# A change to a kernel

A Trainium2 kernel in raw Bass. Each change is traced through the code before it is run; then its result is given, and at the end why.

## The inputs

From the reference program:

~~~python
D_MODEL = 2048
BATCH = 1
SEQ = 256
DEPTH = 1
A_HEADS = 16
A_KV_HEADS = 4
A_HEAD_DIM = 64
A_GROUP = A_HEADS // A_KV_HEADS
WINDOW = 128
A_BLOCK = 128
A_Q_WIDTH = A_HEADS * A_HEAD_DIM
A_KV_WIDTH = A_KV_HEADS * A_HEAD_DIM
N_BUCKETS = 32
MAX_DISTANCE = 128
B_HEADS = 4
B_KEY_DIM = 128
B_VAL_DIM = 256
B_QK_WIDTH = B_HEADS * B_KEY_DIM
B_V_WIDTH = B_HEADS * B_VAL_DIM
B_GATE_RANK = 16
B_GATE_TAU = 16.0
B_CHUNK = 64
D_FF = -(-(8 * D_MODEL) // (3 * 256)) * 256
EPS = 1e-6
NEG_INF = -1e30
IN_SPLITS = (A_Q_WIDTH, A_KV_WIDTH, A_KV_WIDTH,
             B_QK_WIDTH, B_QK_WIDTH, B_V_WIDTH, B_GATE_RANK, B_V_WIDTH,
             D_MODEL, D_MODEL)
IN_WIDTH = sum(IN_SPLITS)
CHUNK = 64
Q_BLOCK = 128
ROPE_THETA = 500000.0
N_MEM = 256
MLA_HEADS = 8
MLA_NOPE = 128
MLA_ROPE = 64
MLA_V = 128
MLA_Q_LORA = 512
MLA_KV_LORA = 256
DSA_HEADS = 8
DSA_HEAD_DIM = 128
DSA_ROT = DSA_HEAD_DIM // 4
IDX_HEADS = 16
IDX_DIM = 64
IDX_ROT = IDX_DIM // 4
TOPK_MAX = 256
X_HEADS = 4
def setup_inputs(seed=0):
    out = dict(first_inputs(seed))
    for name, value in second_inputs(seed + 1).items():
        if name != "x":
            out[name + "_2"] = value
    return out
def setup_inputs(seed=0):
    import zlib
    import numpy as np
    out = dict(_drawn_inputs(seed))
    spreads = {}
    factors = {'sinks': 4.952,
     'gla_norm_g': 3.458,
     'g_cq_2': 8.0,
     'g_ckv_2': 8.0,
     'g_cross_2': 8.0,
     'g_mem_2': 8.0,
     'g_mlp_2': 9.563,
     'g_final_2': 7.934}
    for name, (base, spread) in spreads.items():
        noise = np.random.default_rng([zlib.crc32(name.encode()), seed]).standard_normal(out[name].shape)
        drawn = base * np.exp(spread * noise) if base else spread * noise
        out[name] = __import__('jax').numpy.asarray(drawn.astype(out[name].dtype))
    for name, factor in factors.items():
        out[name] = (out[name] * factor).astype(out[name].dtype)
    return out
~~~

## The kernel

This version passes the check below. Parts that the changes do not touch are left out, as marked.

~~~python
from contextlib import ExitStack
import numpy as np
import concourse.bass as bass
from concourse import mybir
F32 = mybir.dt.float32
F32R = mybir.dt.float32r
I32 = mybir.dt.int32
ALU = mybir.AluOpType
ACT = mybir.ActivationFunctionType
X = mybir.AxisListType.X
P = 128
SEQ, D = 256, 2048
NT = SEQ // P
DC = D // P
# ... lines 15 to 22 left out
G_HEADS, G_KEY, G_VAL, G_RANK, CHUNK = 4, 128, 256, 16, 64
MID = P // 2
M_HEADS, M_NOPE, M_ROPE, M_VAL = 8, 128, 64, 128
S_HEADS, S_DIM, S_ROT = 8, 128, 32
# ... lines 27 to 32 left out
C_HEADS, C_DIM = 4, 128
# ... lines 34 to 37 left out
NEAR, FAR, START, EARLY = "near", "far", "start", "early"
def sevens(n, plans, home=NEAR, ring=((), ()), sums="pool", lhs="hT", by="pool"):
    return dict(n=n, plans=plans, home=home, ring=ring, sums=sums, lhs=lhs, by=by)
# ... lines 41 to 44 left out
SIG_B = sevens((3,), ("0011S01S01S01",), home=EARLY, ring=((0, 1, 2),), sums="dve", lhs="xT", by="dve")
# ... lines 46 to 65 left out
IN1_OBG = IN1_GLOW + G_RANK
IN1_GA = IN1_OBG + G_HEADS * G_VAL
IN1_GB = IN1_GA + D
# ... lines 69 to 76 left out
def constants():
# ... lines 78 to 86 left out
    half = M_ROPE // 2
# ... lines 88 to 99 left out
TRANSPOSES = {
# ... lines 101 to 149 left out
def attention_slots(kind):
    a, n = GROUP0[kind], NGROUPS[kind]
    slots = []
# ... lines 153 to 162 left out
def make_block(w, k0, kc, c0, n, lhs, l0, evac, arg=0, needs=(), turn=0):
    return dict(w=w, k0=k0, kc=kc, c0=c0, n=n, lhs=lhs, l0=l0, evac=evac, arg=arg, needs=needs, norm=NORM_OF.get(w), ahead=0, turn=turn,
                own=False)
# ... lines 166 to 170 left out
def block_pair(w, k0, kc, c0, needs, turn, plan, group, between={}, to=None):
    what, arg = to or ("add", c0)
    b = [make_block(w, k0, kc, c0 + 512 * j, 512, group["lhs"], 0, what, arg + 512 * j, needs, turn) for j in range(2)]
    if to:
        for x in b:
            x["own"] = True
    plain = [k for k in range(kc // CK) if not 1 <= k <= group["n"]]
    k, q, out, part, tiles = [0, 0], 0, [], 0, 0
    for x in plan:
        if x == "S":
            assert min(k) >= 1 and max(k) < len(plain)
            at = [n for n, y in enumerate(out) if y[0] in ("tile", "seven")]
            out[at[-1]:at[-1]] = [("half", h, q, group) for h in range(2)]
            i = at[-2] + (out[at[-2]][0] == "seven")
            out[i:i] = [("summed", sum(y[0] == "tile" for y in out[i:]), q, group)]
            out.append(("seven", b[0], b[1], q, group))
            q += 1
            continue
        j = int(x)
        out.append(("tile", dict(b[1], ahead=1) if j and k[0] < len(plain) else b[j], plain[k[j]]))
        k[j] += 1
        out += between.get(tiles, ())
        tiles += 1
        if q == group["n"] and part < 4:
            out.append(("shared_to", b[0], b[1], group) if to else ("shared", c0, part, group))
            part += 4 if to else 1
        if k[j] == len(plain):
            out.append(("evac", b[j], (0, 1)))
    assert k == [len(plain)] * 2 and q == group["n"], (plan, k, q)
    return out, [("shared", c0, p, group) for p in range(part, 4)]
def both(name):
    return [("T", name, t) for t in range(NT)]
def weave(dense, slots, every):
    out, slots, n, given = [], list(slots), 0, 0
    for s in dense:
        out.append(s)
        if s[0] == "tile":
            n += 1
            if n >= every * (given + 1) and slots:
                out += slots.pop(0)
                given += 1
    for s in slots:
        out += s
    return out
def tile_apart(s):
    return [("part", s[1], s[2], t) for t in range(NT)]
def weave_before_lower(dense, slots):
    out, slots = [], list(slots)
# ... lines 219 to 246 left out
    return dict(n=plan["n"][half], summed=max(plan["n"]), l0=first, home=plan["home"], ring=plan["ring"][half], sums=plan["sums"],
                lhs=plan["lhs"], by=plan["by"], clear=None)
# ... lines 249 to 252 left out
def schedule():
    S = []
    w = lambda c0, n, evac, arg=0, needs=(): block_steps("w_in", 0, DC, c0, n, "xT", 0, evac, arg, needs)
    T = lambda j, t: ("T", f"x{j}", t)
    ssq = lambda n, j: [("ssq", n, j, t) for t in range(NT)]
    roots = lambda n: [("rstd", n, t) for t in range(NT)]
    first = w(0, 512, "qkva", 0, {0: "x0a", 1: "x0b", 2: "x1", 4: "x2", 6: "x3"})
    part = lambda k, t: ("part", first[0][1], k, t)
    S += [("warm", 0), ("gain_T",), T("0a", 0), ("lead",), ("warm", 1), T("0a", 1), ("lead",), part(0, 0), part(0, 1)]
    S += [T("0b", 0), T("0b", 1), ("lead",), part(1, 0), T(1, 0), part(1, 1), T(1, 1), ("lead",)]
    S += [part(2, 0), T(2, 0), part(2, 1), T(2, 1), ("lead",), ("lead",)]
    g = group_of(QKV, 0, 0, DC)
    S += weave(first[3:], [[T(3, 0)] + ssq(1, 0), [T(3, 1)] + ssq(1, 1), ssq(1, 2), ssq(1, 3) + roots(1), [("h_sums", g, 0)]], 1)
# ... lines 266 to 276 stand in the diff
              [("gate_decay",)], both("gq"), [("gate_keys",)], both("gk")]
    slots += [[("state", h)] for h in (0, 2)]
    slots += [[("gla_att", t), ("gla_gain", t)] for t in range(NT)]
    slots += [[("gla_out", 0, 0)], [("gla_out", 0, 2)], [("gla_squares", 0), ("gla_out", 1, 0)], [("gla_root", 0), ("gla_out", 1, 2)]]
# ... lines 281 to 292 stand in the diff
        S += weave(block_steps("w_proj_b", 0, 8, 512 * j, 512, "yT", 8, "merge", 512 * j, ("yb0", "yb1") if not j else ()),
                   [[("h_sums", g[0], 0)] if j == 3 else [], both(f"merged{j - 1}")] if j else [], 1)
    S += [("load_x",), ("gain", 2)]
    merged = tuple(f"merged{j}" for j in range(4))
    one, rest = block_pair("w_out", 0, DC, 0, merged, 0, OUT["plans"][0], g[0], {0: [("h_split", g[0])], 3: both("merged3")})
    two, more = block_pair("w_out", 0, DC, 1024, (), 0, OUT["plans"][1], g[1],
                           {0: rest[:1], 1: rest[1:], 6: pieces_of_norm(2, 0), 8: pieces_of_norm(2, 1), 9: both("u0"), 11: both("u1")})
    assert not more
    S += one + two + pieces_of_norm(2, 2) + pieces_of_norm(2, 3)
    def down(w, k0, turn, units, more, *last):
        needs = (None,) * (6 - len(last)) + last
        g = [group_of(DOWN, half, turn, 24) for half in range(2)]
        one, rest = block_pair(w, k0, 24, 0, needs, turn, DOWN["plans"][0], g[0], {4 - i: both(x) for i, x in enumerate(last[::-1])})
# ... lines 306 to 324 left out
    dense = []
# ... lines 326 to 329 left out
    dense = []
# ... lines 331 to 338 left out
    slots = [[], [], []] + [both(f"iq{j}") for j in range(2)] + [both("ik")]
# ... lines 340 to 345 left out
    dense = []
    for j in range(4):
        dense += block_steps("w_out_2", 0, 8, 512 * j, 512, "xT", 0, "add", 512 * j, () if j else ("a0", "a1"))
    slots = [both("sq0") + both("sk0")] + [both("sq1") + both("sk1")] + attention_slots("S") + [both("s0"), both("s1")]
# ... lines 350 to 362 left out
    values = values[:-2] + tile_apart(values[-2]) + values[-1:] + [("lead",)]
# ... lines 364 to 388 left out
    for t in range(NT):
        S += [("part", last, k, t) for k in range(8 - LEAD, 8)]
        S += [("evac", last, (t,)), ("ssq", 7, 3, t), ("rstd", 7, t)]
        S += [s for j in (0, 2, 1, 3) for s in (("scaled", 7, j, t), ("store", 7, j, t))]
    return number(S)
def hidden_needs(name, n):
    return (None,) * (n - 1) + (name,)
UNIT_STEPS = ("T", "probs_T", "bias_row", "gate_z", "gate_sum", "gate_decay", "state", "gla_att",
# ... lines 397 to 403 stand in the diff
        at = dict(c, nth=seen.get(kind, 0))
        seen[kind] = at["nth"] + 1
        if kind in ("tile", "part"):
            b, k = s[1], s[2]
            if isinstance(b["needs"], dict):
                name = b["needs"].get(k)
# ... lines 410 to 414 left out
            c["lead"] += kind == "tile"
# ... lines 416 to 428 left out
        elif kind == "seven":
            q, group = s[3], s[4]
            own = q not in group["ring"]
# ... lines 432 to 451 left out
        elif kind == "shared":
            at["added"] = c["added"]
            c["added"] += s[2] == 3
            if s[2] == 3:
                for j in range(2):
                    wrote["shared", s[1] // 512 + j] = c["added"]
        elif kind == "sums_back":
            c["back"] += 1
        elif kind == "x_sums":
            at["x_split"] = max(wrote[f"u{j}", 1] for j in range(2))
        elif kind == "evac":
# ... lines 463 to 468 stand in the diff
            c["block"] += 1 in s[2]
            c["hidden"] += 2 * (what == "relu2")
        elif kind == "ssq":
            at["added"] = wrote.get(("shared", s[2]))
            at["block"] = wrote.get(("add", 512 * s[2], s[3]))
            c["squares"] += 2 if s[1] == 3 else 1
        elif kind == "gained":
            at["added"] = wrote.get(("shared", s[2]))
            at["block"] = wrote.get(("add", 512 * s[2], s[3]))
            at["u3"] = wrote.get(("u3", 1))
            wrote["norm"] = s[1]
            wrote["gained", s[2], s[3]] = c["gained"]
# ... lines 481 to 512 left out
            assert c["lead"] == c["tile"] + LEAD
# ... lines 514 to 533 left out
def build(nc, t_in, out):
    SCHEDULE, TILES, LAST_UNIT, SHAPES, LANDED, SEVENTHS = schedule()
    ctx = ExitStack()
    with ctx:
        def sem(name):
            return ctx.enter_context(nc.semaphore(name))
# ... lines 540 to 549 left out
        stat = put("stat", [P, 128])
        sums = put("sums", [P, 9, NT, 4])
# ... lines 552 to 563 left out
        def arena(name, shape, at, dt=F32):
            return put(name, shape, dt, at=ARENA + int(at * K))
        unwanted = arena("unwanted", [P, 512], 104.5, mybir.dt.bfloat16)
        sigB = put("sigB", [P, NT, D], at=X0)
        sigA = arena("sigA", [P, NT, D], 0)
        obg = arena("obg", [P, NT, 1024], 16)
        gain_rows = arena("gain_rows", [DC, P], 16)
        gain_T = arena("gain_T", [P, DC], 18)
        qkva = arena("qkva", [P, NT, 1536], 24)
# ... lines 573 to 575 left out
        still = arena("still", [P, COLS], SH, F32R)
# ... lines 577 to 611 left out
        N, M = max(DOWN["n"]), max(REST_GLU["n"] + REST_RELU["n"])
# ... lines 613 to 672 left out
        acc = [[ctx.enter_context(nc.psum_tensor(f"acc{p}{t}", [P, 512], F32)) for t in range(NT)] for p in range(2)]
# ... lines 674 to 684 left out
        acc_free = [[sem(f"acc{p}{t}_free") for t in range(NT)] for p in range(2)]
        unit_done = sem("unit_done")
        unit_hi = sem("unit_hi")
        unit_free = [sem(f"unit{i}_free") for i in range(2)]
# ... lines 689 to 707 left out
        squares = sem("squares")
        gained = sem("gained")
# ... lines 710 to 713 left out
        result_ready = [sem("result01_ready"), sem("result23_ready")]
        z_exp, z_log = sem("z_exp"), sem("z_log")
        la_ready = sem("la_ready")
        decay_exp = sem("decay_exp")
        gq_ready, gk_ready = sem("gq_ready"), sem("gk_ready")
        obg_tanh = sem("obg_tanh")
# ... lines 720 to 726 stand in the diff
        sums_kept, sums_back, shared_added = sem("sums_kept"), sem("sums_back"), sem("shared_added")
        b_summed, b_hi_split = sem("b_summed"), sem("b_hi_split")
        b_lo_split, shared_read, seven_done = sem("b_lo_split"), sem("shared_read"), sem("seven_done")
        angles_ready, trig_ready = sem("angles_ready"), sem("trig_ready")
        roped = {k: sem(f"roped_{k}") for k in ("idx", "kr", "mq", "dsa")}
        c_squares, c_normed = sem("c_squares"), sem("c_normed")
# ... lines 733 to 740 left out
        def block_read(eng, b, t):
            eng.wait_ge(acc_free[b % 2][t], b // 2 + 1)
# ... lines 743 to 757 left out
        def norm_known(eng, norm, root):
            if norm is not None:
                eng.wait_ge(rstd_ready, root + 1)
        BLOCK = {}
        for s, at in SCHEDULE:
# ... lines 763 to 769 left out
        def piece(name, i, t, norm):
            src, col, width, _, _, _, _ = TRANSPOSES[name]
# ... lines 772 to 799 left out
        def attention(kind):
            if kind == "A":
                return s1, p1, pT1, A_DIM ** -0.5, A_DIM
            scale = {"M": (M_NOPE + M_ROPE) ** -0.5, "S": S_DIM ** -0.5, "C": C_DIM ** -0.5}[kind]
# ... lines 804 to 817 left out
        def left(b, nth, t):
            what, arg, n, ac = b["evac"], b["arg"], b["n"], acc[nth % 2][t]
            to = BUF[what][:, t, arg:arg + n]
            if what == "qkva" and arg < A_HEADS * A_DIM:
                return [(to.rearrange("p (r g d) -> p g r d", r=4, g=2), ac[:].rearrange("p (g r d) -> p g r d", r=4, g=2))]
            if what == "mq":
                heads = ac[:, 0:n].rearrange("p (i d) -> p i d", i=2)
                return [(to[:, 0:256].rearrange("p (i d) -> p i d", i=2), heads[:, :, 0:M_NOPE]),
# ... lines 826 to 832 stand in the diff
        def by_heads(v):
            return v.rearrange("p (g r d) -> p g r d", g=2, r=4)
        def like(b, v):
            return by_heads(v) if b["evac"] == "qkva" else v
        def outputs(kind, t, h, dv):
            to = {"A": qkva, "M": mout, "S": dsa, "C": cqo}[kind]
            return to[:, t, 0:NHEADS[kind] * dv].rearrange("p (i v) -> p i v", v=dv)[:, two_heads(kind, h), :]
# ... lines 840 to 863 left out
        def group_landed(eng, s, at):
            i = at["seven_tile"]
            for h in range(2):
                if s[2] in s[3]["ring"]:
                    eng.wait_ge(w_landed[(i + h) % RING], 16 * LANDED[i + h])
                else:
                    eng.wait_ge(s_landed[h], 16 * (at["places"] + 1))
# ... lines 871 to 876 left out
        block = ctx.enter_context(nc.Block())
        @block.sync
        def _(sp):
# ... lines 880 to 887 left out
            for s, at in SCHEDULE:
# ... lines 889 to 905 left out
                elif s[0] == "seven":
                    b, q, group = s[1], s[3], s[4]
                    r = (b["k0"] + (q + 1) * CK) * P
                    own = q not in group["ring"]
                    if own:
                        sp.wait_ge(lo_split, i - RING + 1)
                        sp.wait_ge(b_summed, 2 * at["seven"])
# ... lines 913 to 949 left out
        def _(pool):
# ... lines 951 to 966 left out
            def rstd(c0, n):
# ... lines 968 to 970 left out
                pool.tensor_tensor(v, v, stat[:, 100:100 + n], ALU.pow).then_inc(rstd_ready, 1)
            def rotate(which, t):
                v, half = heads_view(which, t)
# ... lines 974 to 997 left out
            def b_sums(T, m0, p0, q, r):
                k, m = SEVEN_AT[q], 2 * (m0 + q)
                B = seven_weights(q)
# ... lines 1001 to 1004 left out
            for s, at in SCHEDULE:
                if s[0] == "ssq" and s[1:] == (1, 0, 0):
                    pool.wait_ge(tile_done, 3)
                    pool.dma_start(relb[0:32, :], t_in["rel_bias"]).then_inc(small_in, 16)
                    pool.dma_start(gup[0:G_RANK, :], t_in["w_gate_up"]).then_inc(small_in, 16)
                    pool.dma_start(gup[G_RANK:G_RANK + 1, :], t_in["b_gate"]).then_inc(small_in, 16)
# ... lines 1011 to 1014 left out
                elif s[0] == "gain":
# ... lines 1016 to 1018 left out
                    elif n != 4:
                        pool.wait_ge(gained, at["gained"])
# ... lines 1021 to 1028 left out
                elif s[0] == "gained":
# ... lines 1030 to 1035 left out
                    if n == 3:
                        pool.wait_ge(squares, at["squares"])
                    else:
                        block_read(pool, at["block"], t)
                    if at["added"]:
                        pool.wait_ge(shared_added, at["added"])
                    if n == 2 and j < 2:
                        pool.wait_ge(seven_done, at["seven"])
                    g = gain4 if n == 3 else gain
                    src = u if n == 3 else x_sb
                    pool.tensor_tensor(u[:, t, c], src[:, t, c], g[:, c], ALU.mult).then_inc(gained, 1)
# ... lines 1047 to 1071 left out
                    pool.tensor_tensor(gla[:, t, 0:512], gla[:, t, 0:512], eb[:, t, :], ALU.mult).then_inc(gq_ready, 1)
                elif s[0] == "gate_keys":
                    units_read(pool, LAST_UNIT["gate_sum", 1])
                    for t in range(NT):
                        pool.tensor_tensor(gla[:, t, 512:1024], gla[:, t, 512:1024], enb[:, t, :], ALU.mult).then_inc(
                            gk_ready, 1)
                elif s[0] == "evac" and s[1]["evac"] in ("sigA", "sigB"):
# ... lines 1079 to 1085 stand in the diff
                        pool.tensor_scalar(v, v, 0.5, 0.5, ALU.mult, ALU.add).then_inc(sig_ready, 1)
                elif s[0] == "gla_gain":
                    t = s[1]
                    for arg in (0, 384, 704):
                        block_read(pool, BLOCK["obg", arg], t)
                    v = obg[:, t, :].rearrange("p (h v) -> p h v", h=G_HEADS)
                    pool.tensor_tensor(v, v, glag[:].unsqueeze(1).broadcast_to([P, G_HEADS, G_VAL]), ALU.mult).then_inc(obg_gained, 1)
                elif s[0] == "gla_root":
                    rstd(50 + G_HEADS * s[1], G_HEADS)
                elif s[0] == "evac" and s[1]["evac"] == "merge":
                    j = s[1]["arg"] // 512
                    for t in range(NT):
# ... lines 1098 to 1100 left out
                        pool.tensor_tensor(sigA[:, t, c], sigA[:, t, c], sigB[:, t, c], ALU.add).then_inc(
# ... lines 1102 to 1115 left out
                elif s[0] == "x_split":
                    pool.wait_ge(a_lo_split, at["sums"] + 1)
                    for i, v in enumerate((a_sum_hi, a_sum_lo)):
                        pool.dma_start(keep_sums[i], v[:].bitcast(F32).rearrange("p j i q -> p (j i q)")).then_inc(sums_kept, 16)
                elif s[0] == "h_sums" and s[1]["by"] == "pool":
# ... lines 1121 to 1123 left out
                    pool.wait_ge(seven_done, at["seven"] + 1)
                    if at["kept"]:
                        pool.wait_ge(sums_kept, 32 * at["kept"])
                    input_sums(LHS[group["lhs"]], group["l0"], group["summed"], home["whole"], home["sum"])
                elif s[0] == "sums_back":
                    pool.wait_ge(seven_done, at["seven"] + 1)
                    for i, v in enumerate((a_sum_hi, a_sum_lo)):
                        pool.dma_start(v[:].bitcast(F32).rearrange("p j i q -> p (j i q)"), keep_sums[i]).then_inc(sums_back, 16)
                elif s[0] == "summed" and s[3]["sums"] == "pool":
# ... lines 1133 to 1135 left out
                    pool.wait_ge(x_summed, at["sums"])
                    if s[2] == 0 and s[3]["clear"]:
                        pool.wait_ge(tile_done, s[3]["clear"])
                    B = group_weights(s, at)
                    pool.tensor_tensor(home["b_sum"][:, 0:2], B[:, 2:4], B[:, 0:4:2], ALU.subtract).then_inc(b_summed, 1)
                elif s[0] in ("swiglu_up", "relu2_up"):
                    _, n = loop_of(s)
                    pool.wait_ge(unit_done, at["unit"])
# ... lines 1144 to 1168 left out
        def _(act):
# ... lines 1170 to 1177 left out
            def lead(i):
# ... lines 1179 to 1192 left out
            def hidden_hi(c, t, unit):
                act.wait_ge(unit_done, unit)
# ... lines 1195 to 1201 left out
            for s, at in SCHEDULE:
                U, B = at["unit"], at["block"]
                if s[0] == "lead" or s[0] == "tile":
# ... lines 1205 to 1208 left out
                elif s[0] == "half":
                    h, m, home = s[1], at["seven"], HOME[s[3]["home"]]
                    act.wait_ge(b_summed, 2 * m + h + 1)
                    if h == 0:
                        act.wait_ge(seven_done, m + 1)
                        act.wait_ge(a_lo_split, at["sums"])
                    act.activation(home["b_hi"][:, 2 * h:2 * h + 2], home["b_sum"][:, 2 * h:2 * h + 2], ACT.Copy).then_inc(b_hi_split, 1)
                elif s[0] == "shared" and s[2] == 0:
                    to = HOME[s[3]["home"]]["shared"]
                    act.wait_ge(seven_done, at["seven"] + 1)
                    if at["added"]:
                        act.wait_ge(shared_added, at["added"])
                    act.activation(to[:, 0], psS[:].rearrange("p i k -> p (i k)"), ACT.Copy).then_inc(p1_copied, 1)
                elif s[0] == "shared_to":
                    act.wait_ge(seven_done, at["seven"] + 1)
                    act.activation(own_view(s[1], 0), like(s[1], psS[:].rearrange("p i k -> p (i k)")), ACT.Copy).then_inc(p1_copied, 1)
                elif s[0] == "x_split":
                    act.wait_ge(x_summed, at["sums"] + 1)
                    act.activation(a_sum_hi[:], a_sum[:], ACT.Copy).then_inc(a_hi_split, 1)
                elif s[0] == "h_split":
                    home, v = HOME[s[1]["home"]], slice(0, s[1]["summed"])
                    act.wait_ge(x_summed, at["sums"] + 1)
                    act.activation(home["hi"][:, :, v], home["sum"][:, :, v], ACT.Copy).then_inc(a_hi_split, 1)
                elif s[0] == "scaled" and s[2] < 2:
                    _, n, j, t = s
                    c = slice(512 * j, 512 * j + 512)
                    act.wait_ge(rstd_ready, at["root"] + 1)
                    act.wait_ge(gained, at["gained"] + 1)
                    act.activation(u[:, t, c], u[:, t, c], ACT.Copy, scale=stat[:, 4 * n + t:4 * n + t + 1]).then_inc(
                        result_ready[0], 1)
                elif s[0] == "gain_T":
                    act.wait_ge(gain_turned, 1)
                    act.activation(gain_T[:], psO[:, 0, 0:DC], ACT.Copy).then_inc(gain_T_ready, 1)
                elif s[0] == "ssq":
# ... lines 1243 to 1250 left out
                    if at["added"]:
                        act.wait_ge(shared_added, at["added"])
                    src = mem_sb if n == 0 else x_sb
                    if at["squares"]:
                        act.wait_ge(squares, at["squares"])
                    act.activation(unwanted[:], src[:, t, c], ACT.Square, accum_out=sums[:, n, t, j:j + 1]).then_inc(squares, 1)
                    if n == 3:
                        act.wait_ge(x_gained, 2 * j + t + 1)
                        act.wait_ge(squares, at["squares"] + 1)
                        act.activation(unwanted[:], u[:, t, c], ACT.Square, accum_out=sums[:, 8, t, j:j + 1]).then_inc(
                            squares, 1)
                elif s[0] == "T":
# ... lines 1263 to 1272 left out
                    elif mode == "gain":
                        act.wait_ge(gain_T_ready, 1)
                        act.wait_ge(unit_done, U + 1)
                        for c in range(i0, i0 + n):
                            ins = act.activation(LHS[dst][0][:, c, t * P:(t + 1) * P], bank[U % 2][:, (c - i0) * P:(c - i0 + 1) * P],
                                                 ACT.Copy, scale=gain_T[:, c:c + 1])
                        ins.then_inc(unit_hi, 1)
                    elif mode == "act":
                        act.wait_ge(unit_done, U + 1)
                        scale = G_KEY ** -0.5 if name == "gq" else 1.0
                        act.activation(DST[dst][0:w, i0:i0 + n, t * P:(t + 1) * P], turned(name, U % 2, w, n),
                                       ACT.Copy, scale=scale).then_inc(unit_free[U % 2], 1)
                elif s[0] == "evac":
                    b, what, arg, n = B, s[1]["evac"], s[1]["arg"], s[1]["n"]
                    last = at["tile"] - 1
                    ac = acc[b % 2]
# ... lines 1289 to 1297 stand in the diff
                    elif what == "ckv":
                        acc_ready(act, b, 0, last)
                        norm_known(act, 0, at["root"])
                        act.activation(ckv[:, arg // 512, 0, arg % 512:arg % 512 + n], ac[0][:, 0:n], ACT.Copy, scale=over_rms(0, 0)).then_inc(
                            acc_free[b % 2][0], 1)
                    elif what in BUF and 0 in s[2]:
                        acc_ready(act, b, 0, last)
                        norm_known(act, s[1]["norm"], at["root"])
                        for to, src in left(s[1], b, 0):
                            ins = act.activation(to, src, ACT.Copy, scale=over_rms(s[1]["norm"], 0))
                        ins.then_inc(acc_free[b % 2][0], 1)
                    elif what == "obg":
                        skip = G_RANK if arg == 0 else 0
                        for t in range(NT):
# ... lines 1312 to 1315 left out
                            act.activation(obg[:, t, arg:arg + n - skip], ac[t][:, skip:n], ACT.Tanh,
                                           scale=stat[:, 6 + t:7 + t]).then_inc(
                                obg_tanh, 1)
                    elif what in ("silu", "relu2"):
                        for t in range(NT):
                            acc_ready(act, b, t, last)
                            norm_known(act, s[1]["norm"], at["root"])
                            act.activation(sil[:, t, :] if what == "silu" else hb[:, arg, t, :], ac[t][:],
                                           ACT.Silu if what == "silu" else ACT.Relu,
                                           scale=over_rms(s[1]["norm"], t)).then_inc(acc_free[b % 2][t], 1)
                    elif what in ("sigA", "sigB"):
# ... lines 1327 to 1329 left out
                        for t in range(NT):
                            acc_ready(act, b, t, last)
                            act.activation(buf[:, t, arg:arg + 512], ac[t][:], ACT.Tanh, scale=stat[:, 6 + t:7 + t]).then_inc(
# ... lines 1333 to 1361 left out
                elif s[0] == "gate_sum":
# ... lines 1363 to 1365 left out
                    act.activation(enb[:, t, :], bank[U % 2][:], ACT.Exp, scale=-1.0).then_inc(unit_free[U % 2], 1)
# ... lines 1367 to 1372 left out
                elif s[0] == "gla_squares":
                    t = s[1]
                    units_read(act, U - 1)
                    for h in range(G_HEADS):
                        junk = (eb, enb)[t][:, h // 2, 256 * (h % 2):256 * (h % 2) + 256]
                        act.activation(junk, gla[:, t, 256 * h:256 * h + 256], ACT.Square,
                                       accum_out=stat[:, 50 + 4 * t + h:51 + 4 * t + h]).then_inc(head_squares, 1)
# ... lines 1380 to 1383 left out
                elif s[0] == "idx":
# ... lines 1385 to 1389 left out
                    act.activation(rel[:, n % 2, :, 0:nk], bank[U % 2][:].rearrange("p (i k) -> p i k", i=2)[:, :, 0:nk],
                                   ACT.Relu, scale=1.0 / 32).then_inc(unit_free[U % 2], 1)
                elif s[0] == "c_squares":
                    for i, (c0, n) in enumerate(((0, 512), (512, 256))):
                        for t in range(NT):
                            block_read(act, BLOCK["c", 0], t)
                            block_read(act, BLOCK["c", 416], t)
                            act.activation(mkv[:, t, c0:c0 + n], c_sb[:, t, c0:c0 + n], ACT.Square,
                                           accum_out=stat[:, 66 + 2 * i + t:67 + 2 * i + t]).then_inc(c_squares, 1)
                elif s[0] in ("swiglu_up", "relu2_up"):
# ... lines 1400 to 1408 left out
                    def activated(b, r, more=0):
                        for t in range(NT):
                            act.wait_ge(acc_free[(B + b) % 2][t], (B + b) // 2 + 1 + more + r)
                            v = whole(glu, b, t)
                            act.activation(v, v, ACT.Silu if glu else ACT.Relu, scale=over_rms(2 if glu else 6, t)).then_inc(
                                silu_done if glu else relu_done, 1)
                    def squared(b, r, more=0):
                        for t in range(NT):
                            v = hb[:, b, t, :]
                            act.wait_ge(relu_done, at["relus"] + 2 * b + t + 1 + more * 4 + r * 4)
# ... lines 1419 to 1422 left out
                    def body(r, turns, first):
                        for k in range(16):
# ... lines 1425 to 1436 left out
                            if k == SEVEN_AT[-1] + 2:
                                act.wait_ge(seven_done, m0 + SEVENS + 1 + r * SEVENS)
                                if glu:
                                    act.wait_ge(acc_free[(B + 1) % 2][0], (B + 1) // 2 + r)
# ... lines 1441 to 1451 left out
        def _(pe):
# ... lines 1453 to 1459 left out
            def dense_tile(i, p, free, lhs, l0, kc, n, first, last, more=0, ts=(0, 1)):
                pe.wait_ge(lo_split, i + 1 + more)
                for t in ts:
                    if first and free is not None:
                        pe.wait_ge(acc_free[p][t], free)
# ... lines 1465 to 1503 left out
            def source_ready(name, t, at):
                src, col, w, _, _, _, _ = TRANSPOSES[name]
                if src == "mem":
                    pe.wait_ge(mem_gained, 2 * (col // 512) + t + 1)
                elif src == "x":
# ... lines 1509 to 1512 left out
                    else:
                        pe.wait_ge(x_in[col // 512], 16)
                elif src == "u":
                    pe.wait_ge(gained, at["gained"] + 1)
                elif name[:3] == "glu":
                    block_read(pe, at["block"] - 1, t)
                elif name[:4] == "relu":
                    pe.wait_ge(h2_ready, at["hidden"] - (4 if name in ("relu3", "relu5") else 2) + t + 1)
# ... lines 1521 to 1530 left out
                elif src == "merged":
                    pe.wait_ge(merged_ready, 2 * (col // 512) + t + 1)
# ... lines 1533 to 1567 left out
            for s, at in SCHEDULE:
                U, B = at["unit"], at["block"]
# ... lines 1570 to 1730 left out
                elif s[0] in ("swiglu_up", "relu2_up"):
# ... lines 1732 to 1736 left out
                    def hidden(b, t):
                        transpose_pieces(t, [hb[:, b, t, c * P:(c + 1) * P] for c in range(4)])
                    G0 = at["group"]
                    pe.wait_ge(a_lo_split, at["sums"])
                    def body(r, turns, first):
                        for k, (b, pair, seven) in enumerate(PAIRS):
                            p, free = (B + b) % 2, (B + b) // 2 + r
                            if seven == 0:
                                q = SEVEN_AT.index(k)
                                if first and q == 0 and at["back"]:
                                    pe.wait_ge(sums_back, 32 * at["back"])
# ... lines 1748 to 1759 left out
                        if glu and turns:
                            pe.wait_ge(shared_read, G0 + 2 + r)
                            for t in range(NT):
                                pe.wait_ge(acc_free[(B + 1) % 2][t], (B + 1) // 2 + r)
# ... lines 1764 to 1766 left out
        def _(dve):
# ... lines 1768 to 1772 left out
            def lead(i):
# ... lines 1774 to 1798 left out
            for i, s in enumerate((b_lo_split, b_lo_split, shared_read, seven_done)):
                dve.memset(stat[:, 120 + i:121 + i], 1.0).then_inc(s, 1)
# ... lines 1801 to 1810 left out
            for s, at in SCHEDULE:
                U, B = at["unit"], at["block"]
                if s[0] == "lead" or s[0] == "tile" and "lower later" not in s[3:]:
# ... lines 1814 to 1816 left out
                elif s[0] == "ssq":
                    _, n, j, t = s
                    c = slice(512 * j, 512 * j + 512)
                    if n == 3:
# ... lines 1821 to 1823 left out
                        if at["added"]:
                            dve.wait_ge(shared_added, at["added"])
# ... lines 1826 to 1828 left out
                elif s[0] == "rstd":
                    n, t = s[1], s[2]
                    c = 4 * n + t if n != 3 else 12 + 2 * t
                    dve.wait_ge(squares, at["squares"])
# ... lines 1833 to 1840 left out
                elif s[0] == "half_rms":
                    dve.wait_ge(rstd_ready, at["root"])
                    dve.tensor_scalar(stat[:, 6:8], stat[:, 4:6], 0.5, None, ALU.mult).then_inc(half_known, 1)
                elif s[0] == "norm_x":
                    _, j, t = s
                    v = x_sb[:, t, 512 * j:512 * j + 512]
                    dve.wait_ge(squares, at["squares"])
# ... lines 1848 to 1850 left out
                elif s[0] == "scaled":
# ... lines 1852 to 1856 left out
                    dve.wait_ge(rstd_ready, at["root"] + 1)
                    if j == 2:
                        dve.wait_ge(gained, at["gained"] + 1)
# ... lines 1860 to 1865 left out
                elif s[0] == "T":
                    name, t = s[1], s[2]
                    _, _, w, n, dst, i0, mode = TRANSPOSES[name]
                    if mode == "split":
                        dve.wait_ge(unit_hi, at["split"] + 1)
                        lo(name, U % 2, w, n, LHS[dst], i0, t)
                    elif mode == "halves":
                        dve.wait_ge(unit_hi, at["split"] + 1)
# ... lines 1874 to 1878 left out
                    elif mode == "gain":
                        dve.wait_ge(unit_hi, at["split"] + 1)
# ... lines 1881 to 1893 left out
                elif s[0] == "evac":
                    b, what, arg, n = B, s[1]["evac"], s[1]["arg"], s[1]["n"]
                    last = at["tile"] - 1
                    ac = acc[b % 2]
                    if s[1]["own"]:
                        dve.wait_ge(shared_read, at["group"] + 1)
# ... lines 1900 to 1906 stand in the diff
                        dve.tensor_scalar(ckv[:, arg // 512, 1, arg % 512:arg % 512 + n], ac[1][:, 0:n], over_rms(0, 1), None, ALU.mult).then_inc(
                            acc_free[b % 2][1], 1)
                    elif what in BUF and 1 in s[2]:
                        acc_ready(dve, b, 1, last)
                        norm_known(dve, s[1]["norm"], at["root"])
                        for to, src in left(s[1], b, 1):
                            ins = dve.tensor_scalar(to, src, over_rms(s[1]["norm"], 1), None, ALU.mult)
                        ins.then_inc(acc_free[b % 2][1], 1)
                    elif what == "obg":
                        skip = G_RANK if arg == 0 else 0
                        for t in range(NT):
                            dve.wait_ge(obg_tanh, 2 * (b - BLOCK["obg", 0]) + t + 1)
                            v = obg[:, t, arg:arg + n - skip]
                            dve.scalar_tensor_tensor(out=v, in0=v, scalar=1.0, in1=ac[t][:, skip:n], op0=ALU.add,
                                                     op1=ALU.mult).then_inc(acc_free[b % 2][t], 1)
                    elif what in ("gate_a", "merge"):
                        c = slice(arg, arg + 512)
                        if arg == 0:
                            dve.wait_ge(sig_ready, 16)
                        for t in range(NT):
                            acc_ready(dve, b, t, last)
                            sig = sigA if what == "gate_a" else sigB
                            dve.tensor_tensor(sig[:, t, c], sig[:, t, c], ac[t][:], ALU.mult).then_inc(acc_free[b % 2][t], 1)
                    elif what == "relu2":
                        for t in range(NT):
                            block_read(dve, b, t)
                            v = hb[:, arg, t, :]
                            dve.tensor_tensor(v, v, v, ALU.mult).then_inc(h2_ready, 1)
                    elif what == "glu":
                        for t in range(NT):
# ... lines 1937 to 1939 left out
                            dve.scalar_tensor_tensor(out=hb[:, 0, t, :], in0=ac[t][:], scalar=over_rms(2, t), in1=sil[:, t, :],
                                                     op0=ALU.mult, op1=ALU.mult).then_inc(acc_free[b % 2][t], 1)
                    elif what == "add":
# ... lines 1943 to 1946 left out
                        for t in s[2]:
                            acc_ready(dve, b, t, last)
                            v = x_sb[:, t, arg:arg + 512]
                            dve.tensor_tensor(v, v, ac[t][:], ALU.add).then_inc(acc_free[b % 2][t], 1)
# ... lines 1951 to 1953 left out
                elif s[0] == "summed":
                    m, sum_ = at["seven"], HOME[s[3]["home"]]["b_sum"]
                    B = group_weights(s, at)
                    if s[3]["sums"] == "dve":
                        group_landed(dve, s, at)
                        dve.wait_ge(x_summed, at["sums"])
# ... lines 1960 to 1971 left out
                elif s[0] == "shared":
                    _, c0, part, group = s
# ... lines 1974 to 1986 left out
                    else:
# ... lines 1988 to 1994 left out
                        else:
                            dve.tensor_tensor(x_(1, 1), x_(1, 1), to[:, 0], ALU.add).then_inc(shared_added, 1)
                            dve.wait_ge(shared_added, at["added"] + 1)
# ... lines 1998 to 2005 left out
                elif s[0] == "x_split":
                    dve.wait_ge(a_hi_split, at["sums"] + 1)
                    dve.tensor_tensor(a_sum_lo[:], a_sum[:], a_sum_hi[:].bitcast(F32), ALU.subtract).then_inc(a_lo_split, 1)
                elif s[0] == "h_sums" and s[1]["by"] == "dve":
# ... lines 2010 to 2012 left out
                    dve.wait_ge(seven_done, at["seven"] + 1)
# ... lines 2014 to 2020 left out
                elif s[0] == "h_split":
                    home, v = HOME[s[1]["home"]], slice(0, s[1]["summed"])
                    dve.wait_ge(a_hi_split, at["sums"] + 1)
                    dve.tensor_tensor(home["lo"][:, :, v], home["sum"][:, :, v], home["hi"][:, :, v].bitcast(F32),
                                      ALU.subtract).then_inc(a_lo_split, 1)
                elif s[0] == "scores":
                    g = s[1]
                    kind, t, h, nk = GROUPS[g]
                    sb_, _, _, scale, _ = attention(kind)
# ... lines 2030 to 2054 left out
                elif s[0] == "output":
# ... lines 2056 to 2063 left out
                    dve.tensor_tensor(outputs(kind, t, h, dv), out_bank(kind, g)[:, :, 0:dv],
                                      stat[:, 118:120].unsqueeze(2).broadcast_to([P, 2, dv]), ALU.mult).then_inc(out_done, 1)
# ... lines 2066 to 2163 left out
                elif s[0] == "c_norm":
                    dve.wait_ge(rstd_ready, at["c_root"] + 1)
                    dve.wait_ge(gcq_in, 32)
                    for i, (c0, n) in enumerate(((0, 512), (512, 256))):
                        for t in range(NT):
                            v = c_sb[:, t, c0:c0 + n]
                            dve.scalar_tensor_tensor(out=v, in0=v, scalar=stat[:, 66 + 2 * i + t:67 + 2 * i + t],
                                                     in1=gcq[:, c0:c0 + n], op0=ALU.mult, op1=ALU.mult).then_inc(c_normed, 1)
                elif s[0] in ("swiglu_up", "relu2_up"):
                    glu, n = loop_of(s)
                    T, m0, S0, own = at["tile"], at["seven"], at["split"], steps[0]
# ... lines 2175 to 2259 left out
~~~

## The check

Each version is built for the chip and then run in the instruction-level simulator with its race detector on. The run must end, and the outputs must be finite and agree with the reference within bounds. A version can fail by a data race, a semaphore race, a deadlock, NaN or inf, wrong values, a read of memory that it has not written, or a refusal by the build. The simulator fills memory that was never written with NaN and refuses most reads of bytes that still belong to an earlier tile.

## Change 1, to the kernel above

~~~diff
--- before.py
+++ after.py
@@ -266,11 +266,12 @@
     S += [("half_rms",)]
     S += block_pair("w_in", 0, DC, 512, (), 0, QKV["plans"][0], g, {1: [("bias_row",), ("h_split", g)]}, ("qkva", 512))[0]
     dense = []
+    output_gate = [w(IN1_OBG + c0 - skip, n + skip, "obg", c0) for c0, n, skip in ((0, 384, G_RANK), (384, 320, 0), (704, 320, 0))]
+    dense += output_gate[0]
     for j in range(4):
         dense += w(1536 + 512 * j, 512, "gla", 512 * j)
-    for c0, n, skip in ((0, 384, G_RANK), (384, 320, 0), (704, 320, 0)):
-        dense += w(IN1_OBG + c0 - skip, n + skip, "obg", c0)
-    for j in range(4):
+    dense += output_gate[1] + output_gate[2]
+    for j in range(2):
         dense += w(IN1_GA + 512 * j, 512, "sigA", 512 * j)
     slots = [both(f"aq{j}") for j in range(2)] + [both("ak")] + attention_slots("A")
     slots += [both("glow"), [("gate_z", 0), ("gate_z", 1)], [], [("gate_log",)], [], [("gate_sum", 0)], [("gate_sum", 1)],
@@ -281,12 +282,9 @@
     slots += [[("gla_norm", 0), ("gla_squares", 1)], [("gla_root", 1)], [("gla_norm", 1)]]
     slots += [both("ya0"), both("ya1"), both("yb0"), both("yb1")]
     g = group_of(SIG_B, 0, 0, DC)
-    turns = [i for i, s in enumerate(dense) if s[0] == "tile"]
-    half = turns[7 * 8]
-    woven = weave(dense[:half], slots[:28], 2) + weave(dense[half:], slots[28:] + [[("h_sums", g, 0)]], 1.4)
-    S += woven
-    for j in range(2):
-        S += block_pair("w_in", 0, DC, IN1_GB + 1024 * j, (), 0, SIG_B["plans"][0], g, {} if j else {1: [("h_split", g)]}, ("sigB", 1024 * j))[0]
+    S += weave(dense, slots + [[("h_sums", g, 0)]], 1.38)
+    for i, (c0, name) in enumerate(((IN1_GA + 1024, "sigA"), (IN1_GB, "sigB"), (IN1_GB + 1024, "sigB"))):
+        S += block_pair("w_in", 0, DC, c0, (), 0, SIG_B["plans"][0], g, {} if i else {1: [("h_split", g)]}, (name, 1024 * (i != 1)))[0]
     g = [group_of(OUT, half, 0, DC) for half in range(2)]
     for j in range(4):
         S += block_steps("w_proj_a", 0, 8, 512 * j, 512, "yT", 0, "gate_a", 512 * j, ("ya0", "ya1") if not j else ())
@@ -397,7 +395,7 @@
               "gla_out", "idx")
 def number(steps):
     out, shapes, wrote, seen, apart, sevenths, held = [], {}, {}, {}, set(), {}, {}
-    c = dict(tile=0, lead=0, block=0, unit=0, split=0, hidden=0, seven=0, places=0, group=0, added=0, kept=0, back=0, after=2, relus=0, silus=0, sums=0, squares=0, root=0, gained=0, owned=0)
+    c = dict(tile=0, lead=0, block=0, unit=0, split=0, hidden=0, seven=0, places=0, group=0, added=0, kept=0, back=0, after=2, relus=0, silus=0, sums=0, squares=0, root=0, gained=0, owned=0, sigs=0)
     ahead = 0
     for s in steps:
         kind = s[0]
@@ -463,6 +461,7 @@
             what = s[1]["evac"]
             at["group"] = c["group"]
             c["owned"] += 2 * (what == "qkva" and s[1]["own"])
+            c["sigs"] += 2 * (what != "qkva" and s[1]["own"])
             at["root"] = wrote.get(("root", 1))
             for t in s[2]:
                 wrote[what, s[1]["arg"], t] = c["block"]
@@ -720,7 +719,7 @@
         head_squares = sem("head_squares")
         obg_gained, ob_ready = sem("obg_gained"), sem("ob_ready")
         sig_ready, merged_ready = sem("sig_ready"), sem("merged_ready")
-        own_added, sig_b_tanh = sem("own_added"), sem("sig_b_tanh")
+        own_added, sig_tanh = sem("own_added"), sem("sig_tanh")
         h2_ready = sem("h2_ready")
         silu_done, relu_done, p1_copied = sem("silu_done"), sem("relu_done"), sem("p1_copied")
         x_summed, a_hi_split, a_lo_split = sem("x_summed"), sem("a_hi_split"), sem("a_lo_split")
@@ -826,7 +825,7 @@
                         (to[:, 256:384].rearrange("p (i d) -> p i d", i=2), heads[:, :, M_NOPE:])]
             return [(to, ac[:, 0:n])]
         def own_view(b, t):
-            to = sigB[:, t, b["arg"]:b["arg"] + 512] if b["evac"] == "sigB" else qkva[:, t, b["arg"]:b["arg"] + 512]
+            to = {"sigA": sigA, "sigB": sigB, "qkva": qkva}[b["evac"]][:, t, b["arg"]:b["arg"] + 512]
             if b["evac"] == "qkva" and b["arg"] < A_HEADS * A_DIM:
                 return to.rearrange("p (r g d) -> p g r d", r=4, g=2)
             return by_heads(to) if b["evac"] == "qkva" else to
@@ -1079,7 +1078,7 @@
                     buf, col = (sigA if s[1]["evac"] == "sigA" else sigB), s[1]["arg"]
                     for t in range(NT):
                         if s[1]["own"]:
-                            pool.wait_ge(sig_b_tanh, 2 * (col // 512) + t + 1)
+                            pool.wait_ge(sig_tanh, at["sigs"] + t + 1)
                         else:
                             block_read(pool, at["block"], t)
                         v = buf[:, t, col:col + 512]
@@ -1289,9 +1288,9 @@
                     if s[1]["own"]:
                         for t in range(NT):
                             v = own_view(s[1], t)
-                            if what == "sigB":
+                            if what != "qkva":
                                 block_read(act, at["block"], t)
-                                act.activation(v, v, ACT.Tanh, scale=stat[:, 6 + t:7 + t]).then_inc(sig_b_tanh, 1)
+                                act.activation(v, v, ACT.Tanh, scale=stat[:, 6 + t:7 + t]).then_inc(sig_tanh, 1)
                             else:
                                 act.wait_ge(own_added, at["owned"] + t + 1)
                                 act.activation(v, v, ACT.Copy, scale=over_rms(s[1]["norm"], t)).then_inc(acc_free[b % 2][t], 1)
@@ -1900,7 +1899,7 @@
                         for t in range(NT):
                             acc_ready(dve, b, t, last)
                             v = own_view(s[1], t)
-                            dve.tensor_tensor(v, v, like(s[1], ac[t][:]), ALU.add).then_inc(acc_free[b % 2][t] if what == "sigB" else own_added, 1)
+                            dve.tensor_tensor(v, v, like(s[1], ac[t][:]), ALU.add).then_inc(acc_free[b % 2][t] if what != "qkva" else own_added, 1)
                     elif what == "ckv":
                         acc_ready(dve, b, 1, last)
                         norm_known(dve, 0, at["root"])
~~~

### Trace

1. Hunks in diff order.
 - `schedule`: obg block 0 moves ahead of the four "gla" blocks; obg 384 and 704 follow them. Plain sigA blocks drop from four to two.
 - `schedule`: one `weave(dense, slots + [[("h_sums", g, 0)]], 1.38)` replaces two weaves. Three `block_pair` calls replace two, adding sigA columns 1024 to 2047.
 - `number`: adds counter `sigs`, raised by 2 at each own evac that is not "qkva".
 - Semaphores: `sig_b_tanh` is renamed `sig_tanh`.
 - `own_view`: gains sigA.
 - Pool: waits on `at["sigs"] + t + 1`.
 - ACT: own tanh now covers sigA and increments `sig_tanh`.
 - DVE: an own add increments `acc_free` for anything but "qkva".

2. Weave sizes. `dense` now has 1 + 4 + 2 + 2 = 9 blocks of DC = 16 tile steps, so 144 tiles. `weave` gives one slot each time `n >= 1.38 * (given + 1)`, which allows up to 104 slots, and `for s in slots: out += s` appends any remainder. No slot is lost, and `h_sums` comes out before the first `block_pair`, whose `{1: [("h_split", g)]}` follows it. This closes.

3. Arguments of the three pairs. `(name, 1024 * (i != 1))` gives i=0: sigA, 1024; i=1: sigB, 0; i=2: sigB, 1024. `block_pair` adds 512*j, so sigA receives 1024 and 1536, and sigB receives 0, 512, 1024, 1536. The weight columns IN1_GA+1024, IN1_GB and IN1_GB+1024 agree with those. With plain sigA 0 and 512 every column of both buffers is covered once. `h_split` is emitted only at i=0, for the one shared group.

4. Does `sig_tanh` count match its waits? `at = dict(c, ...)` is taken before `c["sigs"] += 2`, so the first own sigA evac has `at["sigs"]` = 0 and Pool waits for 1, 2. The second waits for 3, 4, and the sixth for 11, 12. ACT increments once per t in the same block order, ending at 12. The qkva own evacs are excluded by `what != "qkva"` on both sides. These counts agree.

5. Does the own sigA evac route through the right handshakes? DVE adds `ac[t]` into `own_view` and increments `acc_free[b % 2][t]`; ACT's `block_read(act, at["block"], t)` waits for that count and then runs Tanh; Pool then runs `tensor_scalar` and increments `sig_ready`. Two plain sigA blocks, two own sigA and four own sigB make 8 × 2 = 16 increments, which is what `dve.wait_ge(sig_ready, 16)` in gate_a wants. `sigA` is F32 in SBUF, `[P, NT, D]`, so the operands are as legal as those of sigB. Which bytes the EARLY home occupies is in lines left out.

6. Which waits still rely on the old block order? The obg evac does. On DVE, unchanged: `dve.wait_ge(obg_tanh, 2 * (b - BLOCK["obg", 0]) + t + 1)`, with `b` = `B = at["block"]`. The ACT side increments `obg_tanh` by one per t: `ACT.Tanh, scale=stat[:, 6 + t:7 + t]).then_inc(obg_tanh, 1)`.
 Before the change the obg blocks were adjacent. Block offsets 0, 1, 2 gave waits 1, 2; 3, 4; 5, 6, and ACT supplied 2, 4, 6.

7. The same by hand after the change. Let obg 0 be block b0. `c["block"] += 1 in s[2]` raises the counter at each block's last evac, whatever its name. The four gla blocks take b0+1 to b0+4, obg 384 is b0+5 and obg 704 is b0+6.
 - obg 0: offset 0, waits 1 and 2; ACT supplies 2. Passes.
 - obg 384: offset 5, waits 2*5+0+1 = 11 and 12; ACT has supplied at most 4 at this block.
 - obg 704: offset 6, waits 13 and 14; ACT's total over all three blocks is 6.
 Nothing in the weave can bring the offset back: `weave` only inserts slots between dense steps and the slots hold no dense block evacs. The filling of `BLOCK` is in lines left out, but its key (evac, arg) and its use as a block index in `block_read(pool, BLOCK["obg", arg], t)` fix its meaning.

8. Can any other increment lift `obg_tanh` to 11? The printed code shows one producer, the obg Tanh in ACT, which runs for two values of t in each of the three `"obg"` evacs. The three blocks come only from the tuple `(0, 384, G_RANK), (384, 320, 0), (704, 320, 0)`. The semaphore therefore stops at 6 even if ACT ran all of them, and no hunk touches this wait.

9. What follows on the machine. DVE stops at the wait for 11 in the evac of obg 384, before its `scalar_tensor_tensor` that increments `acc_free[b % 2][t]`. That accumulator pair is never released, so `pe.wait_ge(acc_free[p][t], free)` at the first later block of the same parity could not pass. The later `"lead"`/`"tile"` splitting on DVE also stops, so `lo_split` stalls, and PE's `pe.wait_ge(lo_split, i + 1 + more)` cannot pass. `gla_gain` on Pool waits through `block_read` for obg 384 as well. Nothing ahead of DVE's wait depends on timing; every schedule reaches it.

10. Moving obg 0 early: its first G_RANK columns are the low-rank gate input "glow", used by a slot after attention, so that input is now produced sooner and its reader comes later. The `skip` of 16 in Tanh and in the DVE step still matches. No failure ahead of step 9 shows here.

11. Weighing. The renamed semaphore, the sigs counter and the sig_ready total close. The non-adjacent obg blocks leave a wait for 11 on a semaphore that can reach at most 6, a certainty on any schedule. The EARLY home's bytes are unseen and rank below it. The forecast is a hang at DVE's evac of the second obg block.

Verdict before the run: it deadlocks (chance of passing: 3 in 100).

### Result

The version deadlocked.

~~~text
DeadlockException: Deadlock detected!
simulate(): machine quiescent with 34 timeline(s) still parked — deadlock:
  core 0 I-20386: parked on SemWait { wait: SyncWait { sync_type: semaphore, id: 173, ant_name: Some("obg_tanh"), wait_mode: sem_ge_imm, wait_value: Some(11), wait_reg: None }, receive_overhead_ns: 7 }
  core 0 I-2131: parked on SemWait { wait: SyncWait { sync_type: semaphore, id: 110, ant_name: Some("acc00_free"), wait_mode: sem_ge_imm, wait_value: Some(5), wait_reg: None }, receive_overhead_ns: 8 }
  core 0 I-3319: parked on SemWait { wait: SyncWait { sync_type: semaphore, id: 114, ant_name: Some("unit_done"), wait_mode: sem_ge_imm, wait_value: Some(49), wait_reg: None }, receive_overhead_ns: 8 }
  core 0 I-354: parked on SemWait { wait: SyncWait { sync_type: semaphore, id: 107, ant_name: Some("lo_split"), wait_mode: sem_ge_imm, wait_value: Some(76), wait_reg: None }, receive_overhead_ns: 0 }
  core 0 I-8684: parked on SemWait { wait: SyncWait { sync_type: semaphore, id: 107, ant_name: Some("lo_split"), wait_mode: sem_ge_imm, wait_value: Some(76), wait_reg: None }, receive_overhead_ns: 29 }
[cut]
~~~

## Trying a fix

Steps 6 to 9 found it: the parked `obg_tanh` wait for 11 is DVE's at obg 384, where `b - BLOCK["obg", 0]` is now 5. The repair must count obg blocks only; indexing `arg` does so and keeps obg 0 early.

~~~diff
--- before.py
+++ after.py
@@ -1915,5 +1915,5 @@
                         skip = G_RANK if arg == 0 else 0
                         for t in range(NT):
-                            dve.wait_ge(obg_tanh, 2 * (b - BLOCK["obg", 0]) + t + 1)
+                            dve.wait_ge(obg_tanh, 2 * (0, 384, 704).index(arg) + t + 1)
                             v = obg[:, t, arg:arg + n - skip]
                             dve.scalar_tensor_tensor(out=v, in0=v, scalar=1.0, in1=ac[t][:, skip:n], op0=ALU.add,
~~~

The waits become 1, 2, then 3, 4, then 5, 6, matching the six increments ACT gives in the same order, so DVE releases every obg accumulator. The single weave may now place `gla_gain` before the evac of obg 704. That holds Pool alone unless another engine needs Pool before that evac. Writing obg 0 early into its arena, where earlier occupants may still be read, is the other risk. Both look smaller than the cured fault. Chance of passing: 77 in 100.

The patched version passed the check.

The run confirms that waits counted by position in `(0, 384, 704)` are met and that the regrouped blocks pass; it was not run on a chip. The patch cures the fault, adds no order and gives up no part of the change. The forecast's two risks did not show in this check. The tuple now repeats the one in `schedule` and must follow it if that changes.

## Why change 1 failed

A wait above a semaphore's total cannot be met; the rule comes from the code, where the ACT Tanh is the printed producer of `obg_tanh`. Before the change only the adjacency of the three obg blocks protected the DVE line: the block distance then equalled the number of obg blocks already passed. A chip would hang too (not run); the Trainium skill's page "Debugging Trainium Hangs" lists unsatisfiable semaphore waits as a cause.

The trace in hindsight. The forecast of the trace was right, and steps 6 to 8 decided it.

Step 2 is false in "9 blocks of DC = 16 tile steps, so 144 tiles" and "up to 104 slots". The removed `half = turns[7 * 8]`, after four gla and three obg blocks, points to 8 tiles a block, as does SIG_B's plan with five plain tiles per block plus three sevens. So there are 72 tiles, and 72 / 1.38 allows 52 slots. Its conclusion stands, since leftover slots are appended.

Steps 5 and 7 marked their left-out lines, the EARLY home and `BLOCK`. The failing run confirms the reading of `BLOCK`. The EARLY doubt is settled, as far as the check reaches, by the patched version, which leaves that home as it is and passed.

To carry over. When blocks are reordered or others are put between them, check each semaphore wait computed from a difference of block indices: it assumes a fixed spacing of the counted blocks (here, that they are adjacent), and its value must be recounted against the increments that the producer really makes.
